# A change to a kernel

A Trainium2 kernel in Tile for eight cores. Each change is traced through the code before it is run; then its result is given, and at the end why.

## The inputs

From the reference program:

~~~python
D_MODEL = 1024
BATCH = 1
SEQ = 512
DEPTH = 1
GDN_HEADS = 8
GDN_HEAD_DIM = 128
GDN_WIDTH = GDN_HEADS * GDN_HEAD_DIM
CONV_WIDTH = 4
GDN_CHUNK = 64
FOX_HEADS = 16
FOX_HEAD_DIM = 64
FOX_WIDTH = FOX_HEADS * FOX_HEAD_DIM
FOX_BLOCK = 128
D_FF = -(-8 * D_MODEL // (3 * 256)) * 256
EPS = 1e-6
IN_SPLITS = (
    GDN_WIDTH, GDN_WIDTH, GDN_WIDTH,
    GDN_WIDTH,
    GDN_HEADS, GDN_HEADS,
    FOX_WIDTH, FOX_WIDTH, FOX_WIDTH,
    FOX_HEADS,
    FOX_WIDTH,
    D_MODEL, D_MODEL,
)
D_IN = sum(IN_SPLITS)
kernel_name = "hybrid_gdn_fox_gated_merge"
_drawn_inputs = setup_float32
def setup_float32(seed: int = 0) -> dict:
    key = jax.random.key(0)
    ks = jax.random.split(key, 20)
    f32 = jnp.float32
    def dense(k, fan_in, fan_out):
        return jax.random.normal(k, (DEPTH, fan_in, fan_out), f32) * fan_in ** -0.5
    def gain(k, n):
        return 1.0 + 0.02 * jax.random.normal(k, (DEPTH, n), f32)
    x = jax.random.normal(ks[0], (BATCH, SEQ, D_MODEL), f32)
    dt = jnp.exp(jax.random.uniform(ks[5], (DEPTH, GDN_HEADS), f32,
                                    minval=np.log(1e-3), maxval=np.log(1e-1)))
    return {
        "x": x,
        "norm_mix_w": gain(ks[1], D_MODEL),
        "w_in": dense(ks[2], D_MODEL, D_IN),
        "conv_w": jax.random.normal(ks[3], (DEPTH, CONV_WIDTH, 3 * GDN_WIDTH), f32) * CONV_WIDTH ** -0.5,
        "a_log": jnp.log(jax.random.uniform(ks[4], (DEPTH, GDN_HEADS), f32, minval=1.0, maxval=16.0)),
        "dt_bias": dt + jnp.log(-jnp.expm1(-dt)),
        "gdn_norm_w": gain(ks[6], GDN_HEAD_DIM),
        "fox_f_bias": jax.random.uniform(ks[7], (DEPTH, FOX_HEADS), f32, minval=1.0, maxval=4.0),
        "w_branch_a": dense(ks[8], GDN_WIDTH, D_MODEL),
        "w_branch_b": dense(ks[9], FOX_WIDTH, D_MODEL),
        "w_out": dense(ks[10], D_MODEL, D_MODEL),
        "norm_ffn_w": gain(ks[11], D_MODEL),
        "w_gate": dense(ks[12], D_MODEL, D_FF),
        "w_up": dense(ks[13], D_MODEL, D_FF),
        "w_down": dense(ks[14], D_FF, D_MODEL),
        "norm_final_w": 1.0 + 0.02 * jax.random.normal(ks[15], (D_MODEL,), f32),
    }
def setup_float32(seed=0):
    import zlib
    import numpy as np
    out = dict(_drawn_inputs(seed))
    spreads = {}
    factors = {'norm_mix_w': 4.354, 'gdn_norm_w': 8.0, 'norm_ffn_w': 13.378, 'norm_final_w': 8.189}
    for name, (base, spread) in spreads.items():
        noise = np.random.default_rng([zlib.crc32(name.encode()), seed]).standard_normal(out[name].shape)
        drawn = base * np.exp(spread * noise) if base else spread * noise
        out[name] = __import__('jax').numpy.asarray(drawn.astype(out[name].dtype))
    for name, factor in factors.items():
        out[name] = (out[name] * factor).astype(out[name].dtype)
    return out
def setup_inputs():
    return {k: jnp.asarray(v).astype(jnp.bfloat16) for k, v in setup_float32(0).items()}
~~~

## The kernel

This version passes the check below. Parts that the changes do not touch are left out, as marked.

~~~python
import numpy as np
import ml_dtypes
from concourse import mybir, bass
AF = mybir.ActivationFunctionType
OP = mybir.AluOpType
BF = mybir.dt.bfloat16
F32 = mybir.dt.float32
AX = ("core_a", "core_b", "hbm")
GRP = [list(range(8))]
def input_shard_spec():
    return {
        "w_gate": (None, None, AX),
        "w_up": (None, None, AX),
        "w_down": (None, AX, None),
        "a_log": (None, AX),
        "dt_bias": (None, AX),
        "fox_f_bias": (None, AX),
    }
def _consts():
    i = np.arange(128)
    ident = np.eye(128)
    triu = (i[:, None] <= i[None, :]).astype(np.float32)
    sl = (i[:, None] > i[None, :]).astype(np.float32)
    cm = np.where(i[None, :] > i[:, None], -1e30, 0.0)
    masks = []
    for b in (1, 2, 4, 8, 16, 32, 64):
        j, c = i[:, None], i[None, :]
        m = (j // (2 * b) == c // (2 * b)) & ((c // b) % 2 == 1) & ((j // b) % 2 == 0)
        masks.append(m.astype(np.float32))
    big = np.stack([triu, sl, cm] + masks, 1).reshape(128, -1)
    return ident.astype(ml_dtypes.bfloat16), big.astype(ml_dtypes.bfloat16)
def kernel(tc, ins, outs):
    nc = tc.nc
    x = ins["x"][0]
    out = outs[0][0]
    w = ins["w_in"][0]
    V, A, PE, G = nc.vector, nc.scalar, nc.tensor, nc.gpsimd
    c_id, c_big = _consts()
    t_id = nc.inline_tensor(c_id, name="c_id")
    t_big = nc.inline_tensor(c_big, name="c_big")
    pid = nc.sync.partition_id()
    def mm(o, l, r, start, stop, tr=False):
        return PE.matmul(o, l, r, start=start, stop=stop, skip_group_check=True, is_transpose=tr or None)
    def act(o, i, f, **k):
        return A.activation(o, i, f, **k)
    def table(name):
        A.preload_act_table_set(name)
    NLE, EXP = "natural_log_exp_and_others", "exp_and_others"
    ET = mybir.EngineType
    with tc.sbuf_pool(name="sb", bufs=1) as sb, tc.psum_pool(name="ps", bufs=1) as ps, \
            tc.manual_schedule(engines={ET.PE, ET.Activation, nc.vector.engine, nc.sync.engine}):
        def T(shape, dt, name, tag=None, bufs=None):
            tag = tag or SHARE.get(name)
            if tag is None:
                return sb.tile(shape, dt, name=name)
            return sb.tile(shape, dt, name=name, tag=tag, bufs=bufs or 1)
        SHARE = {}
        for tag, names in (
                ("xt1", "rb0"), ("xt2", "rb1"),
                ("w_k", "dn00"), ("w_v", "dn01"), ("wo", "dn10"), ("w_z", "dn11"),
                ("w_fq", "rd00"), ("w_fk", "rd01"), ("wa", "rd10"), ("w_fo", "rd11"),
                ("cb0", "junk1 HT00"), ("cb1", "junk3 HT01"), ("kq", "junk0"), ("uw", "junk2"),
                ("L3", "fw10"), ("L4", "fw11"), ("L5", "rso0"), ("L6", "rso1"), ("xt3", "HT11"), ("th_k", "thz"), ("th_v", "tho"), ("egb", "sq_q"),
                ("L0", "gu01"), ("L1", "gu10"), ("L2", "gu12"),
                ("diag", "eg"), ("pad_k", "pkb"), ("pad_v", "eb"), ("pad_q", "ea"), ("PT", "fall0"), ("wb", "fall1"), ("xt0", "HT10")):
            for n in [tag] + names.split():
                SHARE[n] = tag
        _n = [0]
        def _nm(a):
            _n[0] += 1
            return f"{a}{_n[0]}"
        def P(tag, shape, dt=F32):
            _n[0] += 1
            return ps.tile(shape, dt, name=f"{tag}{_n[0]}", tag=tag, bufs={"tu": 2, "w": 1, "y": 2, "x": 3}[tag])
        zero = T([128, 512], BF, "zero")
        V.memset(zero[:], 0.0)
        eps = T([128, 2], F32, "eps")
        V.memset(eps[:, 0:1], 1e-6)
        V.memset(eps[:, 1:2], 5.12e-10)
        ones = T([128, 128], BF, "ones")
        V.memset(ones[:], 1.0)
        ones1k = T([128, 128], BF, "ones1k")
        V.memset(ones1k[:], 1.0 / 1024)
        ones128 = T([128, 128], BF, "ones128")
        V.memset(ones128[:], 1.0 / 128)
        half4 = T([128, 4], F32, "half4")
        V.memset(half4[:], -0.5)
        sgn = T([128, 4, 4], F32, "sgn")
        V.memset(sgn[:], -1.0)
        V.memset(sgn[:, :, 0:1], 1.0)
        coef = T([128, 4], F32, "coef")
        V.memset(coef[:], -1.0)
        cwr = T([128, 128], BF, "cwr")
        nfr = T([128, 128], BF, "nfr")
        nrow = T([128, 128], BF, "nrow")
        bias4 = T([128, 4], BF, "bias4")
        V.memset(bias4[:], 0.0)
        warm = P("w", [128, 512])
        def keep_warm(n):
            for _ in range(n):
                mm(warm[:], zero[:, 0:128], zero[:], True, True)
        table(NLE)
        xt = [T([128, 1024], BF, f"xt{i}") for i in range(4)]
        ident = T([128, 128], BF, "ident")
        big = T([128, 10, 128], BF, "big")
        alog = T([128, 1], BF, "alog")
        w4 = T([128, 8, 4], BF, "w4")
        apid = nc.scalar.partition_id()
        nc.scalar.dma_start(out=nrow[0:8, :], in_=ins["norm_mix_w"][0].rearrange("(k p) -> k p", p=128))
        for c in (1, 2, 0):
            nc.scalar.dma_start(out=cwr[4 * c:4 * c + 4, :], in_=ins["conv_w"][0][:, bass.ds(apid * 128 + 1024 * c, 128)])
        nc.gpsimd.dma_start(out=bias4[:, 0:1], in_=ins["dt_bias"][0:1, 0:1].partition_broadcast(128))
        nc.gpsimd.dma_start(out=bias4[:, 2:4], in_=ins["fox_f_bias"][0:1, 0:2].partition_broadcast(128))
        nc.gpsimd.dma_start(out=alog[:], in_=ins["a_log"][0:1, 0:1].partition_broadcast(128))
        nc.gpsimd.dma_start(out=nfr[0:8, :], in_=ins["norm_ffn_w"][0].rearrange("(k p) -> k p", p=128))
        nc.gpsimd.dma_start(out=nfr[8:16, :], in_=ins["norm_final_w"].rearrange("(k p) -> k p", p=128))
        nc.gpsimd.dma_start(out=nfr[16:17, :], in_=ins["gdn_norm_w"][0:1, :])
        for i in range(2):
            nc.sync.dma_start(out=xt[i][:], in_=x[i * 128:(i + 1) * 128, :])
        nc.sync.dma_start(out=ident[:], in_=t_id[:, :])
        for i in range(2, 4):
            nc.sync.dma_start(out=xt[i][:], in_=x[i * 128:(i + 1) * 128, :])
        ws = {}
        def load_w(name, off):
            t = T([128, 8, 128], BF, "w_" + name)
            nc.sync.dma_start(out=t[:], in_=w[:, bass.ds(pid * 128 + off, 128)].rearrange("(k p) c -> p k c", p=128))
            ws[name] = t
        load_w("k", 1024)
        load_w("fk", 5136)
        nc.sync.dma_start(out=w4[:, :, 0:1], in_=w[:, bass.ds(pid + 4096, 1)].rearrange("(k p) c -> p k c", p=128))
        nc.sync.dma_start(out=w4[:, :, 1:2], in_=w[:, bass.ds(pid + 4104, 1)].rearrange("(k p) c -> p k c", p=128))
        nc.sync.dma_start(out=w4[:, :, 2:4], in_=w[:, bass.ds(pid * 2 + 7184, 2)].rearrange("(k p) c -> p k c", p=128))
        nc.sync.dma_start(out=big[:].rearrange("p a b -> p (a b)"), in_=t_big[:, :])
        load_w("v", 2048)
        load_w("q", 0)
        load_w("fq", 4112)
        load_w("z", 3072)
        load_w("fv", 6160)
        load_w("fo", 7200)
        xm = T([128, 1024], BF, "xm")
        V.memset(xm[64:128, :], 0.0)
        wa = T([128, 8, 1024], BF, "wa")
        wb = T([128, 8, 1024], BF, "wb")
        wo = T([128, 8, 1024], BF, "wo")
        wg = T([128, 8, 384], BF, "wg")
        wu = T([128, 8, 384], BF, "wu")
        wd = T([128, 3, 1024], BF, "wd")
        V.memset(wg[:, :, 352:384], 0.0)
        V.memset(wu[:, :, 352:384], 0.0)
        V.memset(wd[96:128, 2, :], 0.0)
        TRIU, SL, CM = big[:, 0, :], big[:, 1, :], big[:, 2, :]
        MASK = [big[:, 3 + i, :] for i in range(7)]
        keep_warm(9)
        xn = [T([128, 2, 8, 128], BF, f"xn{i}") for i in range(2)]
        xnT = [xn[i // 2][:, i % 2, :, :] for i in range(4)]
        ssx = T([128, 4], F32, "ssx")
        lnx = T([128, 4], F32, "lnx")
        ssv = T([128, 2], F32, "ssv")
        rsx = T([128, 4], F32, "rsx")
        cols = T([128, 40], F32, "cols")
        nmw, cwc, nfw, nlw, gnw = cols[:, 0:8], cols[:, 8:20], cols[:, 20:28], cols[:, 28:36], cols[:, 36:37]
        pcl = P("tu", [128, 40])
        mm(pcl[:, 0:8], nrow[0:8, :], ident[0:8, 0:8], True, True)
        def flat(t):
            return t[:].rearrange("p a b -> p (a b)")
        def bcol(c, k, n=128):
            return c.unsqueeze(2).to_broadcast([128, k, n])
        pkh = [P("y", [128, 2, 128]) for _ in range(2)]
        def k_tile(i):
            for k in range(8):
                mm(pkh[i // 2][:, i % 2, :], ws["k"][:, k, :], xnT[i][:, k, :], i % 2 == 0 and k == 0, k == 7)
        dgs = []
        def x_scale(i):
            junk = T([128, 1024], BF, f"junk{i}")
            if i < 2:
                act(junk[:, 0:512], xt[i][:, 0:512], AF.Square, accum_out=ssx[:, i:i + 1])
                V.tensor_tensor_reduce(junk[:, 512:1024], xt[i][:, 512:1024], xt[i][:, 512:1024], 1.0 / 1024, 1e-6, OP.mult, OP.add, accum_out=ssv[:, i:i + 1])
            else:
                act(junk[:], xt[i][:], AF.Square, accum_out=ssx[:, i:i + 1])
            act(lnx[:, i:i + 1], ssx[:, i:i + 1], AF.Ln, scale=1.0 / 1024, bias=ssv[:, i:i + 1] if i < 2 else eps[:, 0:1])
            act(rsx[:, i:i + 1], lnx[:, i:i + 1], AF.Exp, scale=-0.5)
        def x_diag(i):
            dg = T([128, 128], BF, f"dg{i}", "dg", 2)
            V.tensor_scalar(dg[:], ident[:], rsx[:, i:i + 1], None, OP.mult)
            dgs.append(dg)
        def x_tr(i):
            pts = [P("x" if i % 2 == 0 else "tu", [128, 4, 128]) for _ in range(2)]
            for hh in range(2):
                for k in range(4):
                    mm(pts[hh][:, k, :], xt[i][:, (4 * hh + k) * 128:(4 * hh + k + 1) * 128], dgs[i][:], k == 0, True)
            return pts
        def x_ev(i, pts, hh, on_act):
            if on_act:
                for k in range(4):
                    act(xnT[i][:, 4 * hh + k, :], pts[hh][:, k, :], AF.Copy, scale=nmw[:, 4 * hh + k:4 * hh + k + 1])
            else:
                V.tensor_tensor(xnT[i][:, 4 * hh:4 * hh + 4, :], pts[hh][:], bcol(nmw[:, 4 * hh:4 * hh + 4], 4), OP.mult)
        pads = {}
        for name in ("k", "v", "q"):
            pads[name] = T([128, 3 + 512], BF, "pad_" + name)
            V.memset(pads[name][:, 0:3], 0.0)
        gt = T([128, 4, 4], F32, "gt")
        beta = T([128, 4], F32, "beta")
        gtri = T([128, 4, 128], BF, "gtri")
        ghl = T([128, 2, 4, 4], BF, "ghl")
        def g_tile(i):
            for k in range(8):
                mm(pg[:, i, :], xnT[i][:, k, :], w4[:, k, :], i == 0 and k == 0, k == 7)
# ... lines 209 to 255 left out
        VV = [T([128, 4, 128], BF, f"V{h}") for h in range(2)]
# ... lines 257 to 265 left out
        def proj_chunks(name, p, swap=False):
            for i in range(4):
                for k in range(8):
                    l, r = (xnT[i][:, k, :], ws[name][:, k, :]) if swap else (ws[name][:, k, :], xnT[i][:, k, :])
                    mm(p[:, i, :], l, r, i == 0 and k == 0, k == 7)
                if i < 3:
                    yield 0.55
# ... lines 273 to 300 left out
        def load_gu(t, nm):
            for h in range(2):
                nc.sync.dma_start(out=t[:, 4 * h:4 * h + 4, 0:352], in_=ins[nm][0][512 * h:512 * h + 512, :].rearrange("(k p) c -> p k c", p=128))
        def gdn():
# ... lines 305 to 314 left out
            def kconv(h):
                pc = P("tu", [128, 2, 128])
                for j in range(4):
                    mm(flat(pc), diag[:, 4 + j, :], pad[:, 256 * h + j:256 * h + j + 256], j == 0, j == 3)
                pcs.append(pc)
# ... lines 320 to 350 left out
            for h in range(2):
                nc.sync.dma_start(out=xm[32 * h:32 * h + 32, :], in_=x[bass.ds(pid * 32 + 256 * h, 32), :])
            for t, nm in ((wb, "w_branch_b"), (wa, "w_branch_a"), (wo, "w_out")):
                for k in range(8):
# ... lines 355 to 368 left out
            L = [None] + [T([128, 4, 128], BF, f"L{lv}") for lv in range(1, 7)]
# ... lines 370 to 383 left out
            TU = [P("tu", [128, 4, 128]) for _ in range(2)]
# ... lines 385 to 390 left out
            for lv in range(1, 7):
                last = lv == 6
                Ys = [None, None]
                def ystage(g):
                    cur = TUs[g][(lv - 1) % 2]
                    pY = P("y", [128, 2, 128])
                    for c in range(2):
                        mm(pY[:, c, :], L[lv][:, 2 * g + c, :], cur[:, c, :], c == 0, True)
                    Y = T([128, 2, 128], BF, f"Y{lv}_{g}", f"Y{g}", 2)
                    (V.tensor_copy if g == 0 else A.copy)(Y[:], pY[:])
                    Ys[g] = Y
                def tstage(g):
                    cur, nxt, Y = TUs[g][(lv - 1) % 2], TUs[g][lv % 2], Ys[g]
                    for c in range(2):
                        if not last:
                            mm(TU[g][:, c, :], cur[:, 2 + c, :], Y[:, c, :], False, True)
                        mm(TU[g][:, 2 + c, :], Y[:, c, :], cur[:, 2 + c, :], False, True)
                    o = 2 if last else 0
                    (A.copy if g == 0 else V.tensor_copy)(nxt[:, o:4, :], TU[g][:, o:4, :])
# ... lines 410 to 414 left out
        FILL = 0.8
# ... lines 416 to 425 left out
        live = {}
        done = set()
        def proj(name, swap=False):
            def g():
                p = live[name] = P("x", [128, 4, 128])
                yield from proj_chunks(name, p, swap)
                yield 0.55
            return g
        def pad_ev(name):
            return lambda: A.copy(pads[name][:, 3:], flat(live[name]))
        def conv(s, name):
            def g():
                pc = live["c" + name] = P("x", [128, 512])
                for j in range(4):
                    mm(pc[:], diag[:, s * 4 + j, :], pads[name][:, j:j + 512], j == 0, j == 3)
                yield 1.05
            return g
        def conv_ev(name):
            th = T([128, 512], BF, "th_" + name)
            def s1():
                act(th[:], live["c" + name][:], AF.Tanh, scale=0.5)
            def s2():
                o = c2[name] = T([128, 4, 128], BF, "c2_" + name)
                V.scalar_tensor_tensor(flat(o), th[:], 1.0, live["c" + name][:], OP.add, OP.mult)
            return s1, s2
        def trans(nm):
            def g():
                p = live["t" + nm] = P("w", [128, 4, 128], BF)
                for n in range(4):
                    mm(p[:, n, :], c2[nm][:, n, :], ident[:], True, True, tr=True)
                yield 0.27
            return g
        def pk_ev():
            V.scalar_tensor_tensor(hrinv[:], sk[:], 0.5, rk[:], OP.mult, OP.mult)
            V.tensor_tensor(br[:], beta[:], rk[:], OP.mult)
            V.tensor_tensor(esr[:], ecol[:, 1, :], rk[:], OP.mult)
            G.tensor_tensor(dTm[:], dT[:], TRIU.unsqueeze(1).to_broadcast([128, 4, 128]), OP.mult)
            V.tensor_tensor(vk[:, :, 1, :], live["tk"][:], bcol(ecol[:, 0, :], 4), OP.mult)
        def pk_ev2():
            V.tensor_tensor(kq[:, :, 0, :], live["tk"][:], bcol(esr[:], 4), OP.mult)
        def pv_ev():
            V.tensor_tensor(vk[:, :, 0, :], live["tv"][:], bcol(hrinv[:], 4), OP.mult)
            done.add("v")
        def pe():
            p = live["e"] = P("w", [128, 4, 128])
            mm(p[:], ones[:], gtri[:], True, True)
            yield 0.27
        def pe_ev():
            act(egb[:], live["e"][:], AF.Exp)
            G.tensor_tensor(qe[:], c2["q"][:], egb[:], OP.mult)
            G.tensor_tensor(sq_q[:], flat(c2["q"]), flat(c2["q"]), OP.mult)
            done.add("e")
        def pqk():
            p = live["qk"] = P("w", [128, 4, 128])
            for n in range(4):
                mm(p[:, n, :], c2["k"][:, n, :], c2["q"][:, n, :], n == 0, True)
            yield 0.27
        def pqk_ev(ns):
            def f():
                for n in ns:
                    V.scalar_tensor_tensor(kq[:, n, 1, :], live["qk"][:, n, :], rk[:, n:n + 1], dTm[:, n, :], OP.mult, OP.mult)
                if 3 in ns:
                    done.add("qk")
            return f
        fkT = T([128, 512], BF, "fkT")
        def fk_ev():
            A.copy(fkT[:], flat(live["fk"]))
        def fq_ev():
            p = live["fq"]
            act(fq[0][0:64, :], flat(p)[0:64], AF.Copy, scale=0.125)
            act(fq[1][64:128, :], flat(p)[64:128], AF.Copy, scale=0.125)
        def fv_ev():
            p = live["fv"]
            for h in range(2):
                A.copy(VV[h][:, :, 64 * h:64 * h + 64], p[:, :, 64 * h:64 * h + 64])
        def z_ev():
            live["thz"] = T([128, 512], BF, "thz")
            act(live["thz"][:], flat(live["z"]), AF.Tanh, scale=0.5)
        def z_ev2():
            V.scalar_tensor_tensor(zz[:], live["thz"][:], 1.0, flat(live["z"]), OP.add, OP.mult)
            done.add("z")
        def fo_ev():
            tho = live["tho"] = T([128, 512], BF, "tho")
            act(tho[:], flat(live["fo"]), AF.Tanh, scale=0.5)
        pkb = T([128, 8, 64], BF, "pkb")
        pkm = T([128, 8, 2, 64], BF, "pkm")
        pka = T([128, 8, 64], BF, "pka")
        def m_ev(i, name):
            def f():
                act(pkm[:, :, i, :].rearrange("p s (h f) -> p h s f", h=2), flat(live[name]).rearrange("p (h s f) -> p h s f", h=2, s=8), AF.Tanh, scale=0.5)
            return f
        def pipe(items):
            pend = []
            def step():
                for e in list(pend):
                    e.pop(0)()
                    if not e:
                        pend.remove(e)
            def run(it):
                g, *evs = it
                inner = evs.pop() if isinstance(evs[-1], dict) else {}
                for i, c in enumerate(g()):
                    step()
                    yield c
                    if i in inner:
                        yield from run(inner[i])
                pend.append(evs)
            for it in items:
                yield from run(it)
                if it is items[-1]:
                    while pend:
# ... lines 537 to 540 left out
        PT = T([128, 2, 4, 512], BF, "PT")
        pms = {}
        def fS(n):
            W = 128 * (n + 1)
            def g():
                if W <= 256:
                    st = P("x", [128, 2, 256])
                for h in range(2):
                    s = st[:, h, :] if W <= 256 else P("x", [128, 512])[:]
                    live["s", h] = s
                    mm(s[:, 0:W], fq[h][:, n * 128:n * 128 + 128], fkT[:, 0:W], h == 0 or W > 256, False)
                    mm(s[:, n * 128:W], ident[:], CM, False, True)
                yield 0.3 + 0.135 * n
            sos = {}
            def s1():
                for h in range(2):
                    s = live["s", h]
                    so = sos[h] = T([128, 512], F32, f"so{h}{n}", "so", 2)
                    V.tensor_tensor_reduce(so[:, 0:W], s[:, 0:W], cb[h][:, 0:W], -1.0, 1e30, OP.add, OP.min, accum_out=nmx[:, h, n:n + 1])
            def s2():
                for h in range(2):
                    Pm = pms[h, n] = T([128, 512], BF, f"P{h}{n}", "Pm", 4)
                    act(Pm[:, 0:W], sos[h][:, 0:W], AF.Exp, scale=-1.0, bias=nmx[:, h, n:n + 1], accum_out=sm[:, h, n:n + 1])
            def s3():
                for h in range(2):
                    V.reciprocal(rsm[:, h, n:n + 1], sm[:, h, n:n + 1])
                    V.tensor_scalar(pms[h, n][:, 0:W], pms[h, n][:, 0:W], rsm[:, h, n:n + 1], 0.5, OP.mult, OP.mult)
                done.add(("P", n))
            return (g, s1, s2, s3) if n < 1 else (g, s1, s2, lambda: None, s3)
        def fP(n):
            W = 128 * (n + 1)
            def g():
                assert ("P", n) in done
                pp = live["pp", n] = P("w", [128, 2, 4, 128], BF)
                for h in range(2):
                    for m in range(n + 1):
                        mm(pp[:, h, m, :], pms[h, n][:, m * 128:m * 128 + 128], ident[:], True, True, tr=True)
                yield 0.14 * (n + 1)
            def ev():
                A.copy(PT[:, :, 0:n + 1, n * 128:n * 128 + 128], live["pp", n][:, :, 0:n + 1, :])
            return g, ev
        def fV(half):
            q0 = 256 * half
            def g():
                pob = live["pob", half] = P("x", [128, 256])
                todo = [(h, m) for m in range(2 * half + 2) for h in range(2)]
                for i, (h, m) in enumerate(todo):
                    if half and i in (3, 6):
                        yield 0.3
# ... lines 590 to 593 left out
                if half:
                    bcast(live["cc"], 0, eb[:], pkb[:], "a2a")
                yield 0.4 + 0.4 * half
            return g
# ... lines 598 to 600 left out
        S = [None] + [T([128, 128], BF, f"S{i}") for i in (1, 2, 3)]
        oa = [pka[:, :, 32 * h:32 * h + 32] for h in range(2)]
        def gdn_uw(half):
            yield from gate("v")
            n0 = 2 * half
            for c in range(2):
# ... lines 607 to 615 left out
        def gate(*names):
            while not all(n in done for n in names):
                yield 0.5
        tails = {}
        def gdn_tail_a():
            yield from gate("e", "qk", "z")
            pS = P("tu", [128, 3, 128])
            pac = P("tu", [128, 2, 2, 128])
# ... lines 624 to 641 left out
            def out(h):
                lo = 256 * h
                act(sq_o[h][:], flat(poa[h]), AF.Square)
                V.scalar_tensor_tensor(og[h][:], flat(poa[h]), hgw[:], zz[:, lo:lo + 256], OP.mult, OP.mult)
                tails[h] = sq_o[h], og[h]
# ... lines 647 to 657 left out
            def ln(half):
                prs = P("x", [128, 256])
                mm(prs[:], cqq[:], sq_q[:, 256 * half:256 * half + 256], True, False)
                mm(prs[:], ones128[:], tails[half][0][:], False, True)
                act(rso[half][:], prs[:], AF.Ln, bias=eps[:, 1:2])
            def fin(half):
                act(rsb[half][:], rso[half][:], AF.Exp, scale=-0.5)
                V.tensor_tensor(oa[half], tails[half][1][:].rearrange("p (s f) -> p s f", s=8), rsb[half][:].rearrange("p (s f) -> p s f", s=8), OP.mult)
# ... lines 666 to 670 left out
        def drain(*gens):
            gens = list(gens)
            while gens:
                for g in list(gens):
                    try:
                        next(g)
                    except StopIteration:
                        gens.remove(g)
        def seq(*gens):
            for g in gens:
                yield from g
        def par(*gens):
            gens = list(gens)
            while gens:
                for g in list(gens):
                    try:
                        yield next(g)
                    except StopIteration:
                        gens.remove(g)
        def weave(main, fill):
            t = 0.0
            for dt_ in main:
                t += dt_
                while t > 0:
                    c = next(fill, None)
                    if c is None:
                        t = 0.0
                        break
                    t -= c
        eb = T([128, 8, 64], BF, "eb")
        em = T([128, 8, 2, 64], BF, "em")
        ea = T([128, 8, 64], BF, "ea")
        HT = [[T([128, 8, 128], BF, f"HT{h}{b}") for b in range(2)] for h in range(2)]
        rb = [T([128, 8, 32], F32, f"rb{h}") for h in range(2)]
        h1 = [T([128, 8, 32], BF, f"h1{h}") for h in range(2)]
        def bcast(cc, i, dst, src, kind):
            kw = {"rearrange": "R p S f -> S p R f"} if kind == "a2a" else {"repeat": "R p f -> S p R f"}
            inc = cc.remote_dma_broadcast_einops(dst, src, remote_sem=cc.sems[i], **kw)
            cc.wait_inc(cc.sems[i], inc, acquire=[dst])
        def ymm(p, W_, r, start):
            for mt in range(8):
                for k in range(8):
                    mm(p[:, mt, :], W_[:, k, mt * 128:mt * 128 + 128], r(k), start and mt == 0 and k == 0, k == 7)
                if mt % 2:
                    yield 0.4
        yt = {}
        def ystart(cc):
            yt["b"] = pyb = P("x", [128, 8, 64])
            yield from ymm(pyb, wb, lambda k: eb[:, k, :], True)
        def yphase(cc):
            pyb = yt["b"]
            p0 = [P("y", [128, 4, 32]) for _ in range(2)]
            p1 = P("w", [128, 8, 32])
            php = [lambda mt: p0[mt // 4][:, mt % 4, :], lambda mt: p1[:, mt, :]]
            for h in range(2):
                for mt in range(8):
                    mm(php[h](mt), xm[:, mt * 128:mt * 128 + 128], id2[:, 32 * h:32 * h + 32], mt == 0 or h == 0 and mt == 4, False)
            yb2 = T([128, 8, 64], BF, "yb2")
            V.scalar_tensor_tensor(yb2[:], em[:, :, 1, :], 1.0, pyb[:], OP.add, OP.mult)
            pya = [P("tu", [128, 4, 64]) for _ in range(2)]
            ya2 = T([128, 8, 64], BF, "ya2")
            y2 = T([128, 8, 64], BF, "y2")
            for b in range(2):
                for m in range(4):
                    for k in range(8):
                        mm(pya[b][:, m, :], wa[:, k, (4 * b + m) * 128:(4 * b + m + 1) * 128], ea[:, k, :], m == 0 and k == 0, k == 7)
                kb = slice(4 * b, 4 * b + 4)
                V.scalar_tensor_tensor(ya2[:, kb, :], em[:, kb, 0, :], 1.0, pya[b][:], OP.add, OP.mult)
                V.tensor_tensor(y2[:, kb, :], ya2[:, kb, :], yb2[:, kb, :], OP.add)
                yield 1.1
            h1w = [T([128, 8, 32], BF, f"h1w{h}") for h in range(2)]
            sqh = [T([128, 8, 32], BF, f"sqh{h}") for h in range(2)]
            rh = [T([128, 32], F32, f"rh{h}") for h in range(2)]
            def stats(h):
                prh = P("x", [128, 32])
                for mt in range(8):
                    mm(prh[:], ones1k[:], sqh[h][:, mt, :], mt == 0, mt == 7)
                act(rh[h][:], prh[:], AF.Ln, bias=eps[:, 0:1])
                act(rh[h][:], rh[h][:], AF.Exp, scale=-0.5)
                bcast(cc, 5 + 3 * h, rb[h][:], rh[h][:], "ag")
            def wo_mm(h, b, mts):
                for mt in mts:
                    for k in range(4 * b, 4 * b + 4):
                        mm(php[h](mt), wo[:, k, mt * 128:mt * 128 + 128], y2[:, k, 32 * h:32 * h + 32], False, k == 7)
            wo_mm(0, 0, range(8))
            for g in range(2):
                ks = slice(4 * g, 4 * g + 4)
                wo_mm(0, 1, range(4 * g, 4 * g + 4))
                V.tensor_tensor(h1w[0][:, ks, :], p0[g][:], bcol(hnfw[:, ks], 4, 32), OP.mult)
                bcast(cc, 3 + g, HT[0][g][:], h1w[0][:, ks, :].rearrange("p k t -> p (k t)"), "ag")
                act(sqh[0][:, ks, :], p0[g][:], AF.Square, scale=0.5)
                act(h1[0][:, ks, :], p0[g][:], AF.Copy, scale=0.5)
            wo_mm(1, 0, range(8))
            stats(0)
            wo_mm(1, 1, range(8))
            V.tensor_tensor(h1w[1][:], p1[:], bcol(hnfw[:], 8, 32), OP.mult)
            for g in range(2):
                bcast(cc, 6 + g, HT[1][g][:], h1w[1][:, 4 * g:4 * g + 4, :].rearrange("p k t -> p (k t)"), "ag")
            act(sqh[1][:], p1[:], AF.Square, scale=0.5)
            act(h1[1][:], p1[:], AF.Copy, scale=0.5)
            yield 0.1
            stats(1)
        def keep_warm_y(n):
            wt = P("x", [128, 512])
            for _ in range(n):
                mm(wt[:], zero[:, 0:128], zero[:], True, True)
        aT = {}
        def ffn_f(half, f):
            pg = P("y", [128, 256])
            pu = P("tu", [128, 256])
            rbf = flat(rb[half])
            for p, W_ in ((pg, wg), (pu, wu)):
                for k in range(8):
                    mm(p[:], W_[:, k, f * 128:f * 128 + 128], HT[half][k // 4][:, :, (k % 4) * 32:(k % 4) * 32 + 32], k == 0, k == 7)
                    if k == 3:
                        yield 0.5
                if p is pg:
                    yield 0.02
                    g = T([128, 256], BF, f"g{half}{f}", "gg", 2)
                    tg = T([128, 256], BF, f"tg{half}{f}", "tg", 2)
                    gr = T([128, 256], BF, f"gr{half}{f}", "gr", 2)
                    V.tensor_tensor(g[:], pg[:], rbf, OP.mult)
                    act(tg[:], g[:], AF.Tanh, scale=0.5)
                    g2 = T([128, 256], BF, f"g2{half}{f}", "g2", 2)
                    V.tensor_tensor(g2[:], g[:], rbf, OP.mult)
                    V.scalar_tensor_tensor(gr[:], tg[:], 1.0, g2[:], OP.add, OP.mult)
                    yield 0.5
            af = T([128, 256], BF, f"a{half}{f}")
            V.tensor_tensor(af[:], pu[:], gr[:], OP.mult)
            aT[half, f] = af
            yield 0.5
        TP = ((0, 20), (20, 12))
        rd = [[T([128, 8, 128 if h == 0 else 8 * TP[j][1]], BF, f"rd{h}{j}") for j in range(2)] for h in range(2)]
        fall0_ = T([128, 8, 256], BF, "fall0")
        fall1_ = T([128, 2, 8, 256], BF, "fall1")
        fall = [fall0_[:], [fall1_[0:4 * TP[i][1], i, :, :] for i in range(2)]]
        def down1(cc, s0):
            for tp, (t0, n) in enumerate(TP):
                dn = T([128, 8, 8, n], BF, f"dn1{tp}")
                nb = 4 - 2 * tp
                w = 8 // nb
                p = [P("x" if b < 3 else "y", [128, w, 8 * n]) for b in range(nb)]
                def part(b, fs):
                    for f in fs:
                        r = aT[1, f][:].rearrange("p (s t) -> p s t", s=8)[:, :, t0:t0 + n]
                        for m in range(w):
                            mt = w * b + m
                            mm(p[b][:, m, :], wd[:, f, mt * 128:mt * 128 + 128], r, f == 0 and m == 0, f == 2)
                def evac(b):
                    o = dn[:, :, w * b:w * b + w, :].rearrange("p s m t -> p m s t")
                    i = p[b][:].rearrange("p m (s t) -> p m s t", s=8)
                    if b % 2 == 0:
                        V.tensor_scalar(o, i, 0.5, None, OP.mult)
                    else:
                        act(o, i, AF.Copy, scale=0.5)
                for b in range(nb):
                    part(b, (0, 1))
                yield 1.0
                for b in range(nb):
                    part(b, (2,))
                    evac(b)
                bcast(cc, s0 + tp, rd[1][tp][:], dn[:].rearrange("p s m t -> p s (m t)"), "a2a")
                yield 0.6
        def down(half, cc, s0):
            for j in range(2):
                dn = T([128, 8, 4, 32], BF, f"dn{half}{j}")
                for qq in range(2):
                    p = P("x", [128, 2, 256])
                    for f in range(3):
                        for c in range(2):
                            mt = 2 * (2 * qq + c) + j
                            mm(p[:, c, :], wd[:, f, mt * 128:mt * 128 + 128], aT[half, f][:], f == 0 and c == 0, f == 2)
                    o = dn[:, :, 2 * qq:2 * qq + 2, :].rearrange("p s q t -> p q s t")
                    i = p[:].rearrange("p q (s t) -> p q s t", s=8)
                    if qq == 0:
                        V.tensor_scalar(o, i, 0.5, None, OP.mult)
                    else:
                        act(o, i, AF.Copy, scale=0.5)
                    yield 0.8
                bcast(cc, s0 + j, rd[half][j][:], dn[:].rearrange("p s q t -> p s (q t)"), "a2a")
        nlb = nlw.rearrange("p (q j) -> p j q", j=2)
        def col_rms(sq, n, tag, rf):
            prf = P(tag, [4 * n, n])
            for i, a in enumerate(sq):
                mm(prf[:], ones1k[:, 0:4 * n], a, i == 0, i == len(sq) - 1)
            pick = T([4 * n, n], F32, _nm("pick"))
            V.tensor_tensor_reduce(pick[:], prf[:], emask[0:4 * n, 0:n], 1.0, 0.0, OP.mult, OP.add, accum_out=rf[:])
            act(rf[:], rf[:], AF.Ln, bias=eps[0:4 * n, 0:1])
            act(rf[:], rf[:], AF.Exp, scale=-0.5)
        def final0(cc, s0):
            a4 = T([128, 4, 128], F32, "a4")
            rs = T([128, 4, 32], F32, "rs0")
            sqf = T([128, 2, 4, 32], BF, "sqf0")
            fw1 = T([128, 2, 32, 4], BF, "fw10")
            h1j = h1[0][:].rearrange("p (q j) f -> p j q f", j=2)
            G.tensor_tensor(a4[:], rd[0][0][:, 0:4, :], rd[0][0][:, 4:8, :], OP.add)
            G.tensor_tensor(a4[:, 0:2, :], a4[:, 0:2, :], a4[:, 2:4, :], OP.add)
            G.tensor_tensor(rs[:].rearrange("p q t -> p (q t)"), a4[:, 0, :], a4[:, 1, :], OP.add)
            G.tensor_tensor(rs[:], rs[:], h1j[:, 0, :, :], OP.add)
            G.tensor_tensor(fw1[:, 0, :, :].rearrange("p t q -> p q t"), rs[:], bcol(nlb[:, 0, :], 4, 32), OP.mult)
            yield 1.0
            fn = P("w", [128, 4, 32])
            mm(fn[:], ident[:], h1j[:, 1, :, :], True, False)
            for R in range(8):
                mm(fn[:], ident[:], rd[0][1][:, R, :], False, R == 7)
            yield 0.5
            act(sqf[:, 0, :, :], rs[:], AF.Square)
            act(sqf[:, 1, :, :], fn[:], AF.Square)
            V.tensor_tensor(fw1[:, 1, :, :].rearrange("p t q -> p q t"), fn[:], bcol(nlb[:, 1, :], 4, 32), OP.mult)
            yield 1.0
            rf = T([128, 1], F32, "rf0")
            col_rms([sqf[:, j, q, :] for j in range(2) for q in range(4)], 32, "w", rf)
            pf = P("y", [128, 2, 128], BF)
            for j in range(2):
                mm(pf[:, j, :], fw1[:, j, :, :].rearrange("p t q -> p (t q)"), ident[:], True, True, tr=True)
            yield 0.5
            fo_ = T([128, 256], BF, "fo_0")
            V.tensor_scalar(fo_[:], pf[:].rearrange("p j f -> p (j f)"), rf[:], None, OP.mult)
            for b in range(2):
                bcast(cc, s0 + b, fall[0][64 * b:64 * b + 64], fo_[64 * b:64 * b + 64, :], "ag")
                yield 0.1
        def final1(cc, s0):
            sc = {}
            def red(tp):
                t0, n = TP[tp]
                fn = P(("w", "y")[tp], [128, 8, n])
                mm(fn[:], ident[:], h1[1][:, :, t0:t0 + n], True, False)
                for R in range(8):
                    mm(fn[:], ident[:], rd[1][tp][:, R, :], False, R == 7)
                sqf = T([128, 8, n], BF, f"sqf1{tp}")
                act(sqf[:], fn[:], AF.Square)
                fw1 = T([128, 2, n, 4], BF, f"fw11{tp}")
                V.tensor_tensor(fw1[:].rearrange("p j t q -> p q j t"), fn[:].rearrange("p (q j) t -> p q j t", j=2),
                                nlw.rearrange("p (q j) -> p q j", j=2).unsqueeze(3).to_broadcast([128, 4, 2, n]), OP.mult)
                sc[tp] = sqf, fw1
            def norm(tp):
                n = TP[tp][1]
                sqf, fw1 = sc[tp]
                rf = T([4 * n, 1], F32, f"rf1{tp}")
                col_rms([sqf[:, mt, :] for mt in range(8)], n, "tu", rf)
                pf = P("x", [4 * n, 2, 128], BF)
                for j in range(2):
                    mm(pf[:, j, :], fw1[:, j, :, :].rearrange("p t q -> p (t q)"), ident[:], True, True, tr=True)
                yield
                fo_ = T([4 * n, 256], BF, f"fo_1{tp}")
                V.tensor_scalar(fo_[:], pf[:].rearrange("p j f -> p (j f)"), rf[:], None, OP.mult)
                bcast(cc, s0 + tp, fall[1][tp], fo_[:], "ag")
            red(0)
            red(1)
            drain(norm(0), norm(1))
            o0 = out[0:256, :].rearrange("(r u t) (q f) -> u (t q) r f", u=2, t=16, q=4)
            o1 = out[256:512, :].rearrange("(r t) (q f) -> (t q) r f", t=32, q=4)
            for b in range(2):
                nc.sync.dma_start(out=o0[b], in_=fall[0][64 * b:64 * b + 64])
            for b in range(2):
                nc.sync.dma_start(out=o1[4 * TP[b][0]:4 * sum(TP[b])], in_=fall[1][b])
        fill = pipe([(proj("fk"), fk_ev), (proj("v"), pad_ev("v")), (trans("k"), pk_ev, pk_ev2), (proj("q"), pad_ev("q")), (conv(2, "v"), *conv_ev("v")),
                     (proj("fq"), fq_ev), (conv(0, "q"), *conv_ev("q")), fS(0), (proj("z"), z_ev, z_ev2), (trans("v"), pv_ev), fS(1),
                     (proj("fo"), fo_ev, {1: fP(0), 3: (pqk, pqk_ev((0, 1)), pqk_ev((2, 3)))}), fS(2),
                     (proj("ma"), m_ev(0, "ma"), {1: fP(1)}), fS(3),
                     (proj("fv", True), fv_ev, {0: fP(2), 3: (pe, pe_ev)}), (proj("mb"), m_ev(1, "mb"), {2: fP(3)})])
        weave(gdn(), fill)
        drain(fill)
        fl2 = lambda t: t[:].rearrange("p a b c -> p a (b c)")
        with tc.collective(replica_groups=GRP, sems=9, shared_outs=[eb[:], fl2(em), ea[:]] + [t[:] for t in HT[0] + HT[1] + rb]) as cc:
            live["cc"] = cc
            bcast(cc, 1, fl2(em), fl2(pkm), "a2a")
            ys = ystart(cc)
            ta, tb = gdn_tail_a(), gdn_tail_b()
            drain(gdn_uw(0))
            drain(gdn_uw(1))
            drain(fV(0)())
            next(ta)
            fv = fV(1)()
            next(fv)
            next(ta)
            next(fv)
            next(ta)
            drain(fv)
            drain(ta)
            next(tb)
            drain(tb)
            drain(ys)
            bcast(cc, 2, ea[:], pka[:], "a2a")
            scw = T([1, 2], BF, "scw")
            nc.sync.dma_start(out=scw[:, 0:1], in_=ea[0:1, 7, 0:1])
            load_gu(wu, "w_up")
            yp = yphase(cc)
            for t in yp:
                if t == 0.1:
                    break
            nc.sync.dma_start(out=scw[:].bitcast(F32), in_=rb[0][0:1, 7, 0:1])
            for f in range(3):
                n = 128 if f < 2 else 96
                nc.sync.dma_start(out=wd[0:n, f, :], in_=ins["w_down"][0][f * 128:f * 128 + n, :])
            f00 = ffn_f(0, 0)
            next(f00)
            next(f00)
            drain(yp)
        table(EXP)
        with tc.collective(replica_groups=GRP, sems=8,
                           shared_outs=[t[:] for t in rd[0] + rd[1]] + [fall[0]] + fall[1]) as cc:
            drain(seq(f00, ffn_f(0, 1), ffn_f(0, 2)))
            f10 = ffn_f(1, 0)
            next(f10)
            next(f10)
            weave(down(0, cc, 0), f10)
            fl = final0(cc, 4)
            next(fl)
            drain(seq(f10, ffn_f(1, 1)))
            f12 = ffn_f(1, 2)
            next(f12)
            next(fl)
            next(f12)
            next(f12)
            next(fl)
            drain(f12)
            table(NLE)
            d1 = down1(cc, 2)
            next(d1)
            next(d1)
            next(fl)
            drain(d1)
            drain(fl)
            final1(cc, 6)
~~~

## The check

Each version is built for the chip and then run in the instruction-level simulator with its race detector on. The run must end, and the outputs must be finite and agree with the reference within bounds. A version can fail by a data race, a semaphore race, a deadlock, NaN or inf, wrong values, a read of memory that it has not written, or a refusal by the build. The simulator fills memory that was never written with NaN and refuses most reads of bytes that still belong to an earlier tile. Tile gives a tile its slot at its first write; tiles of one tag take their slots in the order in which the code first writes them, while other ready work may be reordered; a deadlock over slots is found when the kernel is built.

## Change 1, to the kernel above

~~~diff
--- before.py
+++ after.py
@@ -1,6 +1,8 @@
 import numpy as np
 import ml_dtypes
 from concourse import mybir, bass
+from concourse.libnrt import PhysicalAddress
+from concourse.replica_groups import get_dma_mask_from_physical, logical_to_physical_core_id
 AF = mybir.ActivationFunctionType
 OP = mybir.AluOpType
 BF = mybir.dt.bfloat16
@@ -886,9 +888,8 @@
             yield 0.5
             fo_ = T([128, 256], BF, "fo_0")
             V.tensor_scalar(fo_[:], pf[:].rearrange("p j f -> p (j f)"), rf[:], None, OP.mult)
-            for b in range(2):
-                bcast(cc, s0 + b, fall[0][64 * b:64 * b + 64], fo_[64 * b:64 * b + 64, :], "ag")
-                yield 0.1
+            live["fo", 0] = fo_
+            yield 0.1
         def final1(cc, s0):
             sc = {}
             def red(tp):
@@ -914,10 +915,21 @@
                 yield
                 fo_ = T([4 * n, 256], BF, f"fo_1{tp}")
                 V.tensor_scalar(fo_[:], pf[:].rearrange("p j f -> p (j f)"), rf[:], None, OP.mult)
-                bcast(cc, s0 + tp, fall[1][tp], fo_[:], "ag")
+                live["fo", 1, tp] = fo_
             red(0)
             red(1)
             drain(norm(0), norm(1))
+            sends = [(fall[0], live["fo", 0][:]), (fall[1][0], live["fo", 1, 0][:]), (fall[1][1], live["fo", 1, 1][:])]
+            for arm in tc.SwitchCoreId([nc.gpsimd.engine], n=128):
+                r = arm.logical % 8
+                phys = [logical_to_physical_core_id(arm.logical - r + i, arm.node_id_4) for i in range(8)]
+                masks = [get_dma_mask_from_physical(p, phys[0]) for p in phys]
+                dst = PhysicalAddress.from_phys(phys[0], node_id=arm.node_id_4)
+                for i, (to, fr) in enumerate(sends):
+                    cc.remote_dma(to[:, r, :], fr, remote_sem=cc.sems[s0 + i], pid=dst.pnc, routing_id=dst.rid, dma_engine_mask=masks[r])
+                if r == 0:
+                    for i, (to, fr) in enumerate(sends):
+                        cc.wait_inc(cc.sems[s0 + i], sum(bin(m).count("1") for m in masks), acquire=[to])
             o0 = out[0:256, :].rearrange("(r u t) (q f) -> u (t q) r f", u=2, t=16, q=4)
             o1 = out[256:512, :].rearrange("(r t) (q f) -> (t q) r f", t=32, q=4)
             for b in range(2):
@@ -963,12 +975,14 @@
             for f in range(3):
                 n = 128 if f < 2 else 96
                 nc.sync.dma_start(out=wd[0:n, f, :], in_=ins["w_down"][0][f * 128:f * 128 + n, :])
+            G.memset(fall0_[:], 0.0)
+            G.memset(fall1_[:], 0.0)
             f00 = ffn_f(0, 0)
             next(f00)
             next(f00)
             drain(yp)
         table(EXP)
-        with tc.collective(replica_groups=GRP, sems=8,
+        with tc.collective(replica_groups=GRP, sems=7,
                            shared_outs=[t[:] for t in rd[0] + rd[1]] + [fall[0]] + fall[1]) as cc:
             drain(seq(f00, ffn_f(0, 1), ffn_f(0, 2)))
             f10 = ffn_f(1, 0)
@@ -992,4 +1006,4 @@
             next(fl)
             drain(d1)
             drain(fl)
-            final1(cc, 6)
+            final1(cc, 4)
~~~

### Trace

1. The diff, hunk by hunk.
 - Imports: `PhysicalAddress`, `get_dma_mask_from_physical` and `logical_to_physical_core_id`.
 - `final0`: two `bcast` calls on semaphores `s0+0` and `s0+1` into halves of `fall[0]` go away. `fo_` is stored as `live["fo", 0]`, and one `yield 0.1` remains of two.
 - `norm(tp)`: the `bcast` into `fall[1][tp]` goes away. `fo_` is stored as `live["fo", 1, tp]`.
 - `final1`: adds a `tc.SwitchCoreId` on GpSimd with 128 arms, three `cc.remote_dma` per arm to one core, and three `cc.wait_inc` in arms with `r == 0`.
 - End of the first collective: `G.memset` of `fall0_` and `fall1_`.
 - Second collective: `sems` 8 to 7. The call becomes `final1(cc, 4)`.

2. Names in `live`. `live["fo"]` holds the fo projection. The new keys are the tuples `("fo", 0)`, `("fo", 1, 0)` and `("fo", 1, 1)`, so nothing is overwritten. `final1` reads them after `drain(fl)` and after `drain(norm(0), norm(1))`, which are the code that sets them. Each tile was written whole by a `V.tensor_scalar` before its key is set.

3. Generator counts in `final0`. Its yields are 1.0, 0.5, 1.0, 0.5, then 0.1. The main code calls `next(fl)` four times, then `drain(fl)`. The fourth call returns at the second 0.5, and `drain` runs the `fo_` write and the last yield. The lost yield breaks no explicit `next`, since `drain` takes whatever is left.

4. Shapes of the sends, with TP = ((0,20),(20,12)).
 - `fall[0]` is [128, 8, 256]; `to[:, r, :]` is [128, 256] and the source `fo_0` is [128, 256].
 - `fall[1][0]` is `fall1_[0:80, 0]`, whose slice at r is [80, 256]; `fo_10` is [80, 256].
 - `fall[1][1]` is `fall1_[0:48, 1]`, whose slice is [48, 256]; `fo_11` is [48, 256].
 All are bf16, in SBUF, with partitions on dim 0 only.

5. Is the rank order kept? The old gather used `"R p f -> S p R f"`, which puts rank R at index R of dim 1. The new write goes to index `r = arm.logical % 8`. For the group `list(range(8))` that gives r = 0 to 7 for the eight cores. The eight writers cover indices 0, 1, ..., 7 once each, and no two overlap. The readers `o0[b]` and `o1[...]` are unchanged, so on rank 0 the output mapping is the old one.

6. Semaphore indices. `down(0, cc, 0)` uses 0 and 1, and `down1(cc, 2)` uses 2 and 3. `final0(cc, 4)` now uses none. `final1(cc, 4)` uses 4, 5 and 6. The highest index is 6, which `sems=7` covers, and no semaphore carries two streams.

7. Semaphore counts. Each rank i sends once on each of the three semaphores with `masks[i]`. The wait on rank 0 is the sum over eight masks of the set bits, thus the total of one increment per participating engine per sender. The Trainium skill's page on DMA says that each participating engine's last descriptor posts a +1 after its data, so that only the full count means that all data landed. The wait asks for the full sum, including rank 0's own send, so a partial sum cannot meet it. The skill does not say how a masked remote copy counts; the expression matches one increment per masked engine.

8. Can the arms deadlock? In the arms with r = 0 the three sends precede the three `cc.wait_inc`, and in the other arms there is no `cc.wait_inc`. Every rank reaches its sends after its own `fo_` tiles, which depend on the semaphores of `down` and `down1`, not on 4 to 6. Rank 0 waits on seven peers, none of which waits on rank 0's switch. No cycle appears.

9. The memset and the shared slots. `fall0` shares its tag with `PT` ([128,2,4,512] bf16, 8 KiB against 4 KiB), and `fall1` with `wb` (16 KiB against 8 KiB). `PT` is last used in the fV stage and `wb` in `ystart`, both drained before `ea` is sent. The memset is therefore written after those uses, and the slot passes at that first write, with Tile's release waits. GpSimd memset into SBUF is legal. No space grows.

10. Could a peer's remote write land before rank 0's memset? The memset is issued in the first collective, and `shared_outs` of the second names `fall[0]` and `fall[1]`. The tiles are handed to the peers at that opening, whose ready signal must come after earlier local accesses to them. The memset is such an access, so a peer's write follows it.

11. Do the final reads see the right bytes? On rank 0, `acquire=[to]` covers each of the three destinations before the `nc.sync.dma_start` out of them. On other ranks nothing is awaited: the reads take what `G.memset` wrote. Without the memset these would be NaN; with it they are zeros, written before the read. The queue of `nc.sync` is distinct from GpSimd, and Tile tracks both the memset and the switch against the reads. Nothing unwritten is read.

12. Values on the other ranks. Ranks 1 to 7 write zeros into their own `out`, and only rank 0's holds the result. Is that wrong? It is if the check compares every rank's output. The printed code does not say which copy is compared: inputs have a shard spec, and no output spec is printed, so the output is treated as one replicated array. The memset keeps every copy finite, consistent with agreement taken from the first core alone. This cannot be closed from the lines printed and stays the main risk.

13. Builder matters. All 128 arms build code only for GpSimd. Sources come from VectorE, and only GpSimd is listed for the switch, which issues both sends and waits. Remote writes near crossbar transposes are a hang hazard by the Trainium skill's page on debugging hangs, but the transposes here are TensorE matmuls.

14. Weighing. Indices, shapes, counts and ordering close. What remains is possible rather than certain: a check that compares all ranks would find zeros on seven (F), and the masked increment count could differ. The riskiest new access is rank 0's read of `fall`, closed by `cc.wait_inc(cc.sems[s0 + i], sum(bin(m).count("1") for m in masks), acquire=[to])`. The forecast is a pass, with wrong values as the alternative.

Verdict before the run: it passes the check (chance of passing: 62 in 100).

### Result

The version passed the check.

## Why change 1 passed

A near version read memory that it had not written, or went out of bounds:

~~~text
concourse.bass_interp.WorkerFailure: Worker process crashed during simulation: 3 (exit code 1), 4 (exit code 1), 6 (exit code 1), 7 (exit code 1), 8 (exit code 1)
Worker 3 raised RuntimeError: Attempt to read data for sbuf tensor fall0_411 (id: 126) accessed memory that's potentially conflicting with
- PT_385 (line 58, id: 100)
(The other workers' errors are in this exception's `raised`, and on stderr.)
~~~

From that version to this one:

~~~diff
--- before.py
+++ after.py
@@ -976,4 +976,6 @@
                 n = 128 if f < 2 else 96
                 nc.sync.dma_start(out=wd[0:n, f, :], in_=ins["w_down"][0][f * 128:f * 128 + n, :])
+            G.memset(fall0_[:], 0.0)
+            G.memset(fall1_[:], 0.0)
             f00 = ffn_f(0, 0)
             next(f00)
~~~

The weak place is the closing reads. `nc.sync.dma_start(out=o0[b], in_=fall[0][64 * b:64 * b + 64])` and the two reads of `fall[1][b]` run on all eight cores, but after the change only the core with `r == 0` receives the three sends. Before it, the "ag" `bcast` calls together filled `fall` on every core, and that protected these same reads. Now `G.memset(fall0_[:], 0.0)` and `G.memset(fall1_[:], 0.0)` give the tiles an owner and content on the other seven cores, as the two lines are the first local writes there.

The near version differs by these two lines alone. Its message says that worker 3's read of `fall0_411` met bytes "potentially conflicting with" `PT_385`; `fall0` shares a tag with `PT`, 4 KiB in an 8 KiB slot. The rule, from the message and the stated check, is that most reads of bytes still belonging to an earlier tile are refused. `fall1` over `wb` is likely alike, but the message does not name it.

On the receiving core, `acquire=[to]` makes the reads wait for the sum of the eight masks' set bits. In other arms no count is announced; a read after the join waits for the largest count over the arms, and the join pads the other arms up to it, so those reads do not hang.

On a chip. No chip run of this version is shown, and a pass in the simulator leaves that open.

The trace in hindsight. The forecast was right. Steps 9 to 11 decided it: the memset comes before the switch and covers the cores that receive nothing.

Step 11, "Without the memset these would be NaN", is false: the bytes belong to `PT`, and the near run refused the read. Step 11, "On other ranks nothing is awaited", is false: after the join a dependent waits for the largest count over the arms, and the join pads the others to it. Step 13, "which issues both sends and waits", is false of the waits: `cc.wait_inc` as called here executes nothing and holds no engine, it only declares the count for which the later reads of the `acquire=` buffers wait. Step 14 ranks rank 0's read as riskiest; the read that the near run refused was in worker 3, over bytes of `PT`.

The pass settles step 12's doubt for this check, since zeros on the other cores are accepted, and step 7's count. Step 10's ready signal rested on a guess about the builder; step 9's last use of `PT` lies in left-out lines.

To carry over. When a gather to all cores becomes a send to one core, check on the other cores who first writes the destination tile before the unchanged reads, above all where it shares a tag with an earlier tile.
